# A change to a kernel

A Trainium2 kernel in Tile for eight cores. Each change is traced through the code before it is run; then its result is given, and at the end why.

## The inputs

From the reference program:

~~~python
D_MODEL = 1024
BATCH = 1
SEQ = 512
DEPTH = 1
HEAD_DIM = 64
ATT_Q_HEADS = 8
ATT_KV_HEADS = 2
ATT_GROUP = ATT_Q_HEADS // ATT_KV_HEADS
WINDOW = 128
ROPE_THETA = 10000.0
SGU_HEADS = 8
SGU_CHUNK = 128
ATT_WIDTH = ATT_Q_HEADS * HEAD_DIM
KV_WIDTH = ATT_KV_HEADS * HEAD_DIM
SGU_WIDTH = SGU_HEADS * HEAD_DIM
MIX_WIDTH = ATT_WIDTH + SGU_WIDTH
IN_COLS = ATT_WIDTH + 2 * KV_WIDTH + 2 * SGU_WIDTH
SPLITS = (ATT_WIDTH, ATT_WIDTH + KV_WIDTH, ATT_WIDTH + 2 * KV_WIDTH,
          ATT_WIDTH + 2 * KV_WIDTH + SGU_WIDTH)
PEER_HEADS = 8
PEER_N_KEYS = 128
PEER_N_EXPERTS = PEER_N_KEYS * PEER_N_KEYS
PEER_TOPK = 16
PEER_QDIM = 256
PEER_TOKEN_BLOCK = 128
EPS = 1e-6
kernel_name = "hybrid_sgu_swa_sink_peer_block"
_drawn_inputs = setup_float32
def setup_float32(seed: int = 0) -> dict:
    key = jax.random.key(0)
    ks = jax.random.split(key, 24)
    f32 = jnp.float32
    L, D = DEPTH, D_MODEL
    nrm = lambda k, shape, s: jax.random.normal(k, shape, f32) * s
    gain = lambda k, shape: 1.0 + 0.05 * jax.random.normal(k, shape, f32)
    return {
        "x": jax.random.normal(ks[0], (BATCH, SEQ, D), f32),
        "c": jax.random.normal(ks[1], (BATCH, D), f32),
        "w_ada": nrm(ks[2], (L, D, 6 * D), 0.5 * D ** -0.5),
        "b_ada": nrm(ks[3], (L, 6 * D), 0.02),
        "g_pre_mix": gain(ks[4], (L, D)),
        "g_post_mix": gain(ks[5], (L, D)),
        "g_pre_ffn": gain(ks[6], (L, D)),
        "g_post_ffn": gain(ks[7], (L, D)),
        "w_in": nrm(ks[8], (L, D, IN_COLS), D ** -0.5),
        "w_s": nrm(ks[9], (L, SGU_HEADS, SGU_CHUNK, SGU_CHUNK), SGU_CHUNK ** -0.5),
        "b_s": 1.0 + nrm(ks[10], (L, SGU_HEADS, SGU_CHUNK), 0.02),
        "sgu_ln_g": gain(ks[11], (L, SGU_HEADS, HEAD_DIM)),
        "sgu_ln_b": nrm(ks[12], (L, SGU_HEADS, HEAD_DIM), 0.02),
        "sinks": nrm(ks[13], (L, ATT_Q_HEADS), 0.5),
        "g_att_out": gain(ks[14], (L, ATT_WIDTH)),
        "g_sgu_out": gain(ks[15], (L, SGU_WIDTH)),
        "w_out": nrm(ks[16], (L, MIX_WIDTH, D), MIX_WIDTH ** -0.5),
        "w_query": nrm(ks[17], (L, D, PEER_HEADS * PEER_QDIM), D ** -0.5),
        "sub_keys": nrm(ks[18], (L, PEER_HEADS, 2, PEER_N_KEYS, PEER_QDIM // 2), (PEER_QDIM // 2) ** -0.5),
        "expert_down": nrm(ks[19], (L, PEER_N_EXPERTS, D), D ** -0.5),
        "expert_up": nrm(ks[20], (L, PEER_N_EXPERTS, D), PEER_HEADS ** -0.5),
    }
def setup_float32(seed=0):
    import zlib
    import numpy as np
    out = dict(_drawn_inputs(seed))
    spreads = {}
    factors = {'g_post_ffn': 4.131, 'b_s': 3.058, 'sgu_ln_b': 3.895, 'sinks': 7.413}
    for name, (base, spread) in spreads.items():
        noise = np.random.default_rng([zlib.crc32(name.encode()), seed]).standard_normal(out[name].shape)
        drawn = base * np.exp(spread * noise) if base else spread * noise
        out[name] = __import__('jax').numpy.asarray(drawn.astype(out[name].dtype))
    for name, factor in factors.items():
        out[name] = (out[name] * factor).astype(out[name].dtype)
    return out
def setup_inputs():
    return {k: jnp.asarray(v).astype(jnp.bfloat16) for k, v in setup_float32(0).items()}
~~~

## The kernel

This version passes the check below.

~~~python
import numpy as np
from contextlib import ExitStack
import concourse.bass as bass
from concourse import mybir
from concourse.kernels.custom_comms.mesh import tile_mesh_allgather_device, tile_mesh_alltoall_device
BF = mybir.dt.bfloat16
F32 = mybir.dt.float32
F16 = mybir.dt.float16
U32 = mybir.dt.uint32
ALU = mybir.AluOpType
AF = mybir.ActivationFunctionType
AX = mybir.AxisListType
ET = mybir.EngineType
GRP = [list(range(8))]
EPS = 1e-6
def input_shard_spec():
    e = ("core_a", "core_b", "hbm")
    return {
        "w_ada": (None, e, None),
        "c": (None, e),
        "w_s": (None, e, None, None),
        "b_s": (None, e, None),
        "sgu_ln_g": (None, e, None),
        "sgu_ln_b": (None, e, None),
        "sinks": (None, e),
        "expert_down": (None, e, None),
        "expert_up": (None, e, None),
    }
def _const_f32():
    inv = 10000.0 ** (-np.arange(32, dtype=np.float32) / 32)
    ang = np.arange(512, dtype=np.float32)[:, None] * inv[None, :].astype(np.float32)
    cs = np.stack([np.cos(ang), np.sin(ang)], 1).astype(np.float32)
    return cs.reshape(4, 128, 2, 32).transpose(1, 2, 0, 3).reshape(128, 256)
def _const_bf():
    ident = np.eye(128, dtype=np.float32)
    iota = np.broadcast_to(np.arange(128, dtype=np.float32), (128, 128))
    q = np.arange(128)[:, None]
    k = np.arange(256)[None, :] - 128
    diff = q - k
    valid = (diff >= 0) & (diff < 128)
    m1 = np.where(valid, 0.0, -1e30)
    m0 = np.where(valid & (k >= 0), 0.0, -1e30)
    triu = (np.arange(128)[:, None] <= np.arange(128)[None, :]).astype(np.float32)
    bones = np.zeros((128, 128), np.float32)
    bones[:64, :64] = 1.0 / 512
    bones[64:, 64:] = 1.0 / 512
    ones = np.full((128, 128), 1.0 / 1024, np.float32)
    sel = np.zeros((128, 16), np.float32)
    sel[np.arange(128), np.arange(128) % 16] = 1.0
    return np.concatenate([ident, iota, triu, bones, ones, sel, m0, m1, m1], axis=1)
def kernel(tc, ins, outs):
    with tc.manual_schedule(engines={ET.PE, ET.Activation, ET.DVE, ET.SP}):
        _body(tc, ins, outs)
def _body(tc, ins, outs):
    import ml_dtypes
    nc = tc.nc
    V, S, P, T = nc.vector, nc.scalar, nc.gpsimd, nc.tensor
    SP = nc.sync
    cf_d = nc.inline_tensor(_const_f32(), name="cf_tab")
    cb_d = nc.inline_tensor(_const_bf().astype(ml_dtypes.bfloat16), name="cb_tab")
    e1d = nc.dram_tensor("e1d", [8, 64, 128], F32)
    NM2 = 10
    NW4 = 24
    with ExitStack() as ctx:
        cp = ctx.enter_context(tc.sbuf_pool(name="cp", bufs=1))
        wp = ctx.enter_context(tc.sbuf_pool(name="wp", bufs=1))
        pt = ctx.enter_context(tc.psum_pool(name="pt", bufs=2))
        pb = ctx.enter_context(tc.psum_pool(name="pb", bufs=2))
        mctx = ExitStack()
        pm = mctx.enter_context(tc.psum_pool(name="pm", bufs=1))
        def w4(shape, dt, name):
            return wp.tile(shape, dt, name=name, tag="w4", bufs=NW4)
        def m2(shape, dt, name):
            return wp.tile(shape, dt, name=name, tag="m2", bufs=NM2)
        def m1_(shape, dt, name):
            return wp.tile(shape, dt, name=name, tag="m1", bufs=7)
        def bank(shape, dt=F32, name="bk"):
            return pb.tile(shape, dt, name=name, tag="b")
        def tbank(shape, dt=F32, name="tk"):
            return pt.tile(shape, dt, name=name, tag="t")
        gtile = cp.tile([1, 16], F32, name="gtile")
        gate_n = [0]
        def gate(src):
            j = gate_n[0]
            gate_n[0] += 1
            SP.dma_start(out=gtile[0:1, j:j + 1], in_=src)
        pid = SP.partition_id()
        vpid = V.partition_id()
        NCB = 128 * 5 + 16 + 768
        rows = cp.tile([96, 128], BF, name="rows")
        cb = cp.tile([128, NCB], BF, name="cb")
        cf = cp.tile([128, 256], F32, name="cf")
        wadv = ins["w_ada"][0]
        P.dma_start(out=cb[:, 0:656], in_=cb_d[:, 0:656])
        P.dma_start(out=rows[0:48, :], in_=ins["b_ada"][0].rearrange("(r c) -> r c", c=128))
        cpt = cp.tile([128, 1], BF, name="cpt")
        S.dma_start(out=cpt[:], in_=ins["c"][0].unsqueeze(1))
        wada1 = w4([128, 2048], BF, "wada1")
        S.dma_start(out=wada1[:], in_=wadv[:, 0:2048])
        xall = wp.tile([128, 4, 1024], BF, name="xall", tag="xall", bufs=1)
        for hf in range(2):
            S.dma_start(out=xall[:, 2 * hf:2 * hf + 2], in_=ins["x"][0].rearrange("(b p) d -> p b d", p=128)[:, 2 * hf:2 * hf + 2])
        xt = [xall[:, b] for b in range(4)]
        win = wp.tile([128, 8, 320], BF, name="win")
        wv = ins["w_in"][0].rearrange("(k p) c -> p k c", p=128)
        def ld_win(j, b):
            off = (pid // 4) * 64 + b if j in (1, 2) else pid * 64 + b
            SP.dma_start(out=win[:, :, j * 64:(j + 1) * 64], in_=wv[:, :, bass.ds(off, 64)])
        for i, nm in enumerate(("g_pre_mix", "g_post_mix", "g_pre_ffn", "g_post_ffn")):
            P.dma_start(out=rows[48 + 8 * i:56 + 8 * i, :], in_=ins[nm][0].rearrange("(r c) -> r c", c=128))
        P.dma_start(out=rows[80:88, 0:64], in_=ins["g_att_out"][0].rearrange("(r c) -> r c", c=64))
        P.dma_start(out=rows[80:88, 64:128], in_=ins["g_sgu_out"][0].rearrange("(r c) -> r c", c=64))
        identb = cb[:, 0:128]
        iota = cb[:, 128:256]
        triu = cb[:, 256:384]
        bones = cb[:, 384:512]
        onesb = cb[:, 512:640]
        sel16 = cb[:, 640:656]
        masks = [cb[:, 656:1168], cb[:, 912:1424]]
        epst = cp.tile([128, 1], F32, name="epst")
        mh = cp.tile([128, 4], F32, name="mh")
        dm = cp.tile([128, 2], F32, name="dm")
        V.memset(epst[:], EPS)
        V.memset(mh[:], -0.5)
        V.memset(dm[:, 0:1], 1.0)
        kT = wp.tile([64, 5, 128], F16, name="kT")
        V.memset(kT[:, 0, :], 0.0)
        def preload(func):
            S.activation(dm[:, 1:2], dm[:, 0:1], func)
        wz = cp.tile([128, 512], BF, name="wz")
        V.memset(wz[:], 0.0)
        def warm(n, where=None):
            t = (where or bank)([128, 512], name="warm")
            for _ in range(n):
                T.matmul(t[:], lhsT=wz[:, 0:128], rhs=wz[:], start=True, stop=True)
        ce = cp.tile([128, 1], F32, name="ce")
        ca = cp.tile([128, 1], F32, name="ca")
        cc = cp.tile([128, 2], F16, name="cc")
        preload(AF.Exp)
        S.activation(ce[:], cpt[:], AF.Exp, scale=-1.0)
        preload(AF.Gelu)
        V.tensor_scalar(ce[:], ce[:], 1.0, None, op0=ALU.add)
        V.reciprocal(ce[:], ce[:])
        V.tensor_tensor(out=ca[:], in0=ce[:], in1=cpt[:], op=ALU.mult)
        V.tensor_copy(cc[:, 0:1], ca[:])
        V.tensor_tensor(out=cc[:, 1:2], in0=ca[:], in1=cc[:, 0:1], op=ALU.subtract)
        def ada(w, n, nm):
            pm_ = tbank([128, n, 2], name="pmod" + nm)
            for f in range(n):
                T.matmul(pm_[:, f, :], lhsT=w[f // 16][:, f % 16 * 128:(f % 16 + 1) * 128], rhs=cc[:], start=True, stop=True)
            mine = cp.tile([128, n], F32, name="mymod" + nm)
            V.tensor_reduce(mine[:], pm_[:], axis=AX.X, op=ALU.add)
            allm = cp.tile([128, 8, n], F32, name="modg" + nm)
            tile_mesh_allgather_device(tc, allm[:], mine[:], "R P F -> S P R F", replica_groups=GRP, stream="ada" + nm)
            return allm, mine
        modg1, mine1 = ada([wada1], 16, "1")
        warm(7)
        gate(mine1[0:1, 0:1])
        for j, b in ((0, 0), (1, 512), (2, 640), (3, 768), (4, 1280)):
            ld_win(j, b)
        SP.dma_start(out=cf[:], in_=cf_d[:])
        SP.dma_start(out=cb[:, 656:1424], in_=cb_d[:, 656:1424])
        wsn = cp.tile([128, 128], BF, name="wsn")
        SP.dma_start(out=wsn[:], in_=ins["w_s"][0, 0])
        bs_b = cp.tile([128, 1], BF, name="bs_b")
        SP.dma_start(out=bs_b[:], in_=ins["b_s"][0, 0].unsqueeze(1))
        lng = cp.tile([128, 64], BF, name="lng")
        lnb = cp.tile([128, 64], BF, name="lnb")
        snk_b = cp.tile([128, 1], BF, name="snk_b")
        SP.dma_start(out=lng[:], in_=ins["sgu_ln_g"][0].to_broadcast([128, 64]))
        SP.dma_start(out=lnb[:], in_=ins["sgu_ln_b"][0].to_broadcast([128, 64]))
        SP.dma_start(out=snk_b[:], in_=ins["sinks"][:, :].to_broadcast([128, 1]))
        edv = ins["expert_down"][0].rearrange("(i j) d -> j i d", j=128)
        ed_st = {}
        def ld_ed(i2):
            ed_st[i2] = w4([128, 2, 1024], BF, f"ed{i2}")
            for a in range(2):
                SP.dma_start(out=ed_st[i2][:, a, :], in_=edv[:, 2 * i2 + a, :])
        edT = {}
        fillq = list(range(16))
        def fill(n, eng, where=None):
            for _ in range(n):
                i = fillq.pop(0)
                if i % 2 == 0:
                    edT[i // 2] = w4([128, 2, 8, 128], BF, f"edT{i // 2}")
                p8 = (where or (tbank if i % 2 else bank))([128, 8, 128], BF, name=f"pe{i}")
                for k in range(8):
                    T.transpose(p8[:, k, :], ed_st[i // 2][:, i % 2, k * 128:(k + 1) * 128], identb)
                d = edT[i // 2][:, i % 2]
                if eng == "V":
                    V.tensor_copy(d, p8[:])
                elif eng == "S":
                    S.copy(d, p8[:])
                else:
                    late.append((d, p8))
        late = []
        def evac():
            for d, p8 in late:
                S.copy(d, p8[:])
            late.clear()
        def xbank(shape, dt=F32, name="xk"):
            return pm.tile(shape, dt, name=name, tag="fx", bufs=2)
        wada2 = []
        for q in range(2):
            t = w4([128, 2048], BF, f"wada2{q}")
            SP.dma_start(out=t[:], in_=wadv[:, 2048 + q * 2048:4096 + q * 2048])
            wada2.append(t)
        ld_ed(0)
        ld_ed(1)
        ld_ed(2)
        ld_ed(3)
        wo = []
        def ld_wo(h2_):
            t = w4([128, 2, 1024], BF, f"wo{h2_}")
            for a in range(2):
                SP.dma_start(out=t[a * 64:(a + 1) * 64, :, :],
                             in_=ins["w_out"][0][a * 512 + h2_ * 128:a * 512 + h2_ * 128 + 128, :].rearrange("(h p) d -> p h d", p=64))
            wo.append(t)
        ld_wo(0)
        ld_wo(1)
        xT = []
        for half in range(2):
            xT.append(w4([128, 4, 512], BF, f"xT{half}"))
        ss = cp.tile([128, 4], F32, name="ss")
        identf = cp.tile([128, 128], F32, name="identf")
        identh = cp.tile([128, 128], F16, name="identh")
        ii = cp.tile([128, 64], F32, name="ii")
        junk = m2([128, 1024], BF, "junk")
        vT = cp.tile([128, 88], F32, name="vT")
        def rowsT():
            ps = tbank([128, 88], BF, name="pv")
            T.transpose(ps[:], rows[0:88, :], identb[0:88, 0:88])
            V.tensor_copy(vT[:], ps[:])
        def xblock(b):
            S.activation(junk[:], xt[b], AF.Square, accum_out=ss[:, b:b + 1])
            p8 = tbank([128, 8, 128], BF, name=f"px{b}")
            for k in range(8):
                T.transpose(p8[:, k, :], xt[b][:, k * 128:(k + 1) * 128], identb)
            for hf in range(2):
                (S.copy if b == 3 else V.tensor_copy)(xT[hf][:, :, b * 128:(b + 1) * 128], p8[:, hf * 4:hf * 4 + 4, :])
        xblock(0)
        xblock(1)
        rowsT()
        warm(3)
        gpm, gqm, gpf, gqf, gout = (vT[:, 48 + 8 * i:56 + 8 * i] for i in range(5))
        mod1 = cp.tile([128, 16], F32, name="mod1")
        V.tensor_reduce(mod1[:], modg1[:].rearrange("p r f -> p f r"), axis=AX.X, op=ALU.add)
        V.tensor_tensor(out=mod1[:], in0=mod1[:], in1=vT[:, 0:16], op=ALU.add)
        sh1, sc1 = mod1[:, 0:8], mod1[:, 8:16]
        a1 = cp.tile([128, 8], F32, name="a1")
        V.scalar_tensor_tensor(a1[:], sc1, 1.0, gpm, op0=ALU.add, op1=ALU.mult)
        shh = cp.tile([128, 8, 2], F16, name="shh")
        V.tensor_copy(shh[:], sh1.unsqueeze(2).to_broadcast([128, 8, 2]))
        xblock(2)
        xblock(3)
        msq = cp.tile([128, 4], F32, name="msq")
        r = cp.tile([128, 4], F32, name="r")
        V.tensor_scalar(msq[:], ss[:], 1.0 / 1024, EPS, op0=ALU.mult, op1=ALU.add)
        P.tensor_tensor(out=r[:], in0=msq[:], in1=mh[:], op=ALU.pow)
        ctr = cp.tile([128, 4, 32], F32, name="ctr")
        strr = cp.tile([128, 4, 32], F32, name="strr")
        P.tensor_tensor(out=ctr[:], in0=cf[:, 0:128].rearrange("p (b f) -> p b f", b=4), in1=r[:].unsqueeze(2).to_broadcast([128, 4, 32]), op=ALU.mult)
        P.tensor_tensor(out=strr[:], in0=cf[:, 128:256].rearrange("p (b f) -> p b f", b=4), in1=r[:].unsqueeze(2).to_broadcast([128, 4, 32]), op=ALU.mult)
        wd = wp.tile([128, 8, 320], F16, name="wd")
        for k in range(8):
            if k in (2, 5):
                S.activation(wd[:, k, :], win[:, k, :], AF.Copy, scale=a1[:, k:k + 1])
            else:
                V.tensor_scalar(wd[:, k, :], win[:, k, :], a1[:, k:k + 1], None, op0=ALU.mult)
        rin = cp.tile([128, 4], F32, name="rin")
        rin2 = cp.tile([128, 4, 2], F16, name="rin2")
        V.tensor_tensor(out=rin[:], in0=msq[:], in1=r[:], op=ALU.mult)
        V.tensor_copy(identh[:], identb)
        V.tensor_copy(rin2[:, :, 0], rin[:])
        V.tensor_tensor(out=rin2[:, :, 1], in0=rin[:], in1=rin2[:, :, 0], op=ALU.subtract)
        V.tensor_copy(identf[:], identb)
        V.tensor_tensor(out=ii[:], in0=identb[:, 0:64], in1=identb[:, 64:128], op=ALU.add)
        bs = cp.tile([128, 1], F32, name="bs")
        V.tensor_copy(bs[:], bs_b[:])
        ppq = xbank([128, 4, 128], name="ppq")
        ppv = pm.tile([128, 2, 512], F32, name="ppv")
        def pv_(b):
            return ppv[:, b // 2, b % 2 * 192:b % 2 * 192 + 192]
        warm(2)
        pbias = bank([2, 320], name="pbias")
        for k in range(8):
            T.matmul(pbias[:], lhsT=shh[:, k, :], rhs=win[:, k, :], start=(k == 0), stop=(k == 7))
        bias2 = cp.tile([2, 320], F16, name="bias2")
        S.copy(bias2[:], pbias[:])
        prr = bank([2, 4, 128], F16, name="prr")
        rrow = cp.tile([2, 4, 128], F16, name="rrow")
        for k in range(8):
            for b in range(4):
                T.matmul(ppq[:, b, :], lhsT=xT[k // 4][:, k % 4, b * 128:(b + 1) * 128], rhs=wd[:, k, 0:128], start=(k == 0 and b == 0), stop=False)
            if k == 5:
                for b in range(4):
                    T.transpose(prr[:, b, :], rin2[:, b, :], identh[:])
                V.tensor_copy(rrow[:], prr[:])
        for b in range(4):
            T.matmul(ppq[:, b, :], lhsT=rrow[:, b, :], rhs=bias2[:, 0:128], start=False, stop=(b == 3))
        p1 = xbank([128, 128], BF, name="pws")
        T.transpose(p1[:], wsn[:], identb)
        psc = []
        for pr in range(2):
            t = bank([128, 2, 256], name=f"psc{pr}")
            psc.append(t)
            T.matmul(t[:].rearrange("p a k -> p (a k)"), lhsT=identb, rhs=masks[pr], start=True, stop=False)
        t1 = m2([128, 4, 4, 32], F32, "t1")
        t2 = m2([128, 4, 4, 32], F32, "t2")
        qk16 = m1_([128, 4, 128], F16, "qk16")
        def cw_(t, n):
            return t[:].unsqueeze(2).to_broadcast([128, 4, n, 32])
        pq4 = ppq[:].rearrange("p b (g f) -> p b g f", f=32)
        t1a = t1[:].rearrange("p b (h a) f -> p b h a f", h=2)
        t2a = t2[:].rearrange("p b (h a) f -> p b h a f", h=2)
        qka = qk16[:].rearrange("p b (h a f) -> p b h a f", h=2, a=2)
        V.tensor_tensor(out=t1[:], in0=pq4, in1=cw_(ctr, 4), op=ALU.mult)
        V.tensor_tensor(out=t2[:], in0=pq4, in1=cw_(strr, 4), op=ALU.mult)
        V.tensor_tensor(out=qka[:, :, :, 0, :], in0=t1a[:, :, :, 0, :], in1=t2a[:, :, :, 1, :], op=ALU.subtract)
        V.tensor_tensor(out=qka[:, :, :, 1, :], in0=t1a[:, :, :, 1, :], in1=t2a[:, :, :, 0, :], op=ALU.add)
        uv = m2([128, 4, 128], F32, "uv")
        v16 = m1_([128, 4, 64], F16, "v16")
        for k in range(5):
            for b in range(4):
                T.matmul(pv_(b), lhsT=xT[k // 4][:, k % 4, b * 128:(b + 1) * 128], rhs=wd[:, k, 128:320], start=(k == 0 and b % 2 == 0), stop=False)
        pqk = [tbank([64, 4, 128], F16, name=f"pqk{a}") for a in range(2)]
        for a in range(2):
            for b in range(4):
                T.transpose(pqk[a][:, b, :], qk16[:, b, a * 64:(a + 1) * 64], identh[:])
        qT = m1_([64, 4, 128], F16, "qT")
        S.activation(qT[:], pqk[0][:], AF.Copy, scale=0.125)
        V.tensor_copy(kT[:, 1:5, :], pqk[1][:])
        wsT = cp.tile([128, 128], BF, name="wsT")
        V.tensor_tensor(out=wsT[:], in0=p1[:], in1=triu, op=ALU.mult)
        for k in range(5, 8):
            for b in range(4):
                T.matmul(pv_(b), lhsT=xT[k // 4][:, k % 4, b * 128:(b + 1) * 128], rhs=wd[:, k, 128:320], start=(k == 0 and b % 2 == 0), stop=False)
        for b in range(4):
            T.matmul(pv_(b), lhsT=rrow[:, b, :], rhs=bias2[:, 128:320], start=False, stop=(b % 2 == 1))
        for b in range(4):
            S.activation(uv[:, b, :], pv_(b)[:, 64:192], AF.Gelu, scale=r[:, b:b + 1])
        preload(AF.Exp)
        snk = cp.tile([128, 1], F32, name="snk")
        V.tensor_copy(snk[:], snk_b[:])
        p16 = m2([128, 4, 256], F16, "p16")
        den = cp.tile([128, 4], F32, name="den")
        negm = cp.tile([128, 4], F32, name="negm")
        mx = cp.tile([128, 4], F32, name="mx")
        for pr in range(2):
            for a in range(2):
                b = pr * 2 + a
                T.matmul(psc[pr][:, a, :], lhsT=qT[:, b, :], rhs=kT[:, b:b + 2, :].rearrange("p a b -> p (a b)"), start=False, stop=(a == 1))
        for pr in range(2):
            if pr:
                mv = cp.tile([128, 4, 2], F32, name="mv")
                bst = cp.tile([128, 4, 6], F32, name="bst")
                for b in range(4):
                    V.bn_stats(bst[:, b, :], uv[:, b, 64:128])
                for b in range(4):
                    V.bn_aggr(mv[:, b, :], bst[:, b, :])
                rs = cp.tile([128, 4], F32, name="rs")
                V.tensor_scalar(rs[:], mv[:, :, 1], EPS, None, op0=ALU.add)
                P.tensor_tensor(out=rs[:], in0=rs[:], in1=mh[:], op=ALU.pow)
                modg2, mine2 = ada(wada2, 32, "2")
                gate(mine2[0:1, 0:1])
                for h2_ in range(2, 4):
                    ld_wo(h2_)
            V.tensor_reduce(mx[:, 2 * pr:2 * pr + 2], psc[pr][:], axis=AX.X, op=ALU.max)
            V.tensor_scalar(negm[:, 2 * pr:2 * pr + 2], mx[:, 2 * pr:2 * pr + 2], snk[:], -1.0, op0=ALU.max, op1=ALU.mult)
            for a in range(2):
                b = pr * 2 + a
                S.activation(p16[:, b, :], psc[pr][:, a, :], AF.Exp, bias=negm[:, b:b + 1], accum_out=den[:, b:b + 1])
        V.tensor_tensor(out=v16[:].rearrange("p (g b) c -> p g b c", g=2), in0=ppv[:, :, 0:384].rearrange("p g (b c) -> p g b c", b=2)[:, :, :, 0:64],
                        in1=r[:].rearrange("p (g b) -> p g b", g=2).unsqueeze(3).to_broadcast([128, 2, 2, 64]), op=ALU.mult)
        sk_e = cp.tile([128, 4], F32, name="sk_e")
        S.activation(sk_e[:], negm[:], AF.Exp, bias=snk[:])
        fill(2, "late", xbank)
        vn = m1_([128, 4, 64], F32, "vn")
        vn16 = m1_([128, 4, 64], F16, "vn16")
        rden = cp.tile([128, 4], F32, name="rden")
        ppt = [bank([128, 4, 128], F16, name=f"ppt{a}") for a in range(2)]
        for b in range(4):
            for a in range(2):
                if b == 0 and a == 0:
                    continue
                T.transpose(ppt[b // 2][:, b % 2 * 2 + a, :], p16[:, b, a * 128:(a + 1) * 128], identh[:])
        pT = m2([128, 8, 128], F16, "pT")
        V.tensor_copy(pT[:, 1:4, :], ppt[0][:, 1:4, :])
        S.copy(pT[:, 4:8, :], ppt[1][:])
        evac()
        for E, bb in ((V, (0, 1)), (P, (2, 3))):
            h_ = slice(bb[0], bb[1] + 1)
            for b in bb:
                E.tensor_scalar(vn[:, b, :], uv[:, b, 64:128], mv[:, b, 0:1], rs[:, b:b + 1], op0=ALU.subtract, op1=ALU.mult)
            E.tensor_tensor(out=vn[:, h_], in0=vn[:, h_], in1=lng[:].unsqueeze(1).to_broadcast([128, 2, 64]), op=ALU.mult)
            E.tensor_tensor(out=vn16[:, h_], in0=vn[:, h_], in1=lnb[:].unsqueeze(1).to_broadcast([128, 2, 64]), op=ALU.add)
        V.tensor_tensor(out=rden[:], in0=den[:], in1=sk_e[:], op=ALU.add)
        V.reciprocal(rden[:], rden[:])
        patt = bank([128, 4, 64], name="patt")
        for b in range(4):
            T.matmul(patt[:, b, :], lhsT=pT[:, 2 * b + 1, :], rhs=v16[:, b, :], start=True, stop=(b == 0))
            if b:
                T.matmul(patt[:, b, :], lhsT=pT[:, 2 * b, :], rhs=v16[:, b - 1, :], start=False, stop=True)
        pmx = tbank([128, 4, 64], name="pmx")
        T.matmul(pmx[:].rearrange("p a b -> p (a b)"), lhsT=wsT[:], rhs=vn16[:].rearrange("p a b -> p (a b)"), start=True, stop=True)
        as_ = m2([128, 4, 128], F32, "as_")
        V.scalar_tensor_tensor(as_[:, :, 64:128], pmx[:], bs[:], uv[:, :, 0:64], op0=ALU.add, op1=ALU.mult)
        V.tensor_tensor(out=as_[:, :, 0:64], in0=patt[:], in1=rden[:].unsqueeze(2).to_broadcast([128, 4, 64]), op=ALU.mult)
        ysend = m2([128, 8, 64], F32, "ysend")
        for hf in range(2):
            pas = bank([128, 2, 128], name=f"pas{hf}")
            for b in range(2):
                T.transpose(pas[:, b, :], as_[:, 2 * hf + b, :], identf[:])
            (V.tensor_copy if hf else S.copy)(ysend[:].rearrange("p s (b t) -> p s b t", b=4)[:, :, 2 * hf:2 * hf + 2], pas[:].rearrange("p b (s t) -> p s b t", s=8))
        preload(AF.Sqrt)
        yT = m2([128, 8, 64], F32, "yT")
        tile_mesh_alltoall_device(tc, yT[:], ysend[:], replica_groups=GRP, stream="mix")
        mctx.close()
        pc = ctx.enter_context(tc.psum_pool(name="pc", bufs=4))
        def cbank(shape, dt=F32, name="bk"):
            return pc.tile(shape, dt, name=name, tag="c")
        gate(ysend[0:1, 0, 0:1])
        wq = []
        wqv = ins["w_query"][0].rearrange("(k p) c -> p k c", p=128)
        def ld_wq(k):
            t = w4([128, 2048], BF, f"wq{k}")
            for a in range(2):
                SP.dma_start(out=t[:, a * 1024:(a + 1) * 1024], in_=wqv[:, k, a * 1024:(a + 1) * 1024])
            wq.append(t)
        ld_ed(4)
        ld_ed(5)
        for k in range(8):
            ld_wq(k)
        def vp(out, in0, in1, op):
            for E, k in ((V, slice(0, 6)), (P, slice(6, 8))):
                E.tensor_tensor(out=out[:, k], in0=in0[:, k], in1=in1[:, k], op=op)
        def bc(v, w=64):
            return v.unsqueeze(2).to_broadcast([128, 8, w])
        def norm_sq(src, name, w=64):
            sq = wp.tile([128, 8, w], BF, name="sq" + name, tag="sq", bufs=2)
            S.activation(sq[:], src, AF.Square)
            return sq
        def norm_sum(sq, ones_l, name, w=64):
            pss = tbank([128, w], name="pss" + name)
            for k in range(8):
                T.matmul(pss[:], lhsT=ones_l, rhs=sq[:, k, :], start=(k == 0), stop=(k == 7))
            rt = cp.tile([128, w], F32, name="rt" + name)
            S.activation(rt[:], pss[:], AF.Sqrt, bias=epst[:])
            V.reciprocal(rt[:], rt[:])
            return rt[:].unsqueeze(1).to_broadcast([128, 8, w])
        warm(1, cbank)
        fill(2, "V")
        sq = norm_sq(yT[:], "y")
        yg = m2([128, 8, 64], F32, "yg")
        vp(yg, yT, bc(gout), ALU.mult)
        rr = norm_sum(sq, bones, "y")
        yh = m1_([128, 8, 64], F16, "yh")
        vp(yh, yg, rr, ALU.mult)
        mod2 = cp.tile([128, 32], F32, name="mod2")
        V.tensor_reduce(mod2[:], modg2[:].rearrange("p r f -> p f r"), axis=AX.X, op=ALU.add)
        V.tensor_tensor(out=mod2[:], in0=mod2[:], in1=vT[:, 16:48], op=ALU.add)
        gt1, sh2, sc2, gt2 = (mod2[:, 8 * i:8 * i + 8] for i in range(4))
        a2 = cp.tile([128, 8], F32, name="a2")
        V.scalar_tensor_tensor(a2[:], sc2, 1.0, gpf, op0=ALU.add, op1=ALU.mult)
        gg1 = cp.tile([128, 8], F32, name="gg1")
        V.tensor_tensor(out=gg1[:], in0=gt1, in1=gqm, op=ALU.mult)
        gg2 = cp.tile([128, 8], F32, name="gg2")
        V.tensor_tensor(out=gg2[:], in0=gt2, in1=gqf, op=ALU.mult)
        xoT = cp.tile([128, 8, 64], F32, name="xoT")
        for half in range(2):
            V.tensor_copy(xoT[:, half * 4:half * 4 + 4, :].rearrange("p k (b t) -> p k b t", b=4),
                          xT[half][:].rearrange("p k (b q) -> p k b q", b=4)[:, :, :, bass.ds(vpid * 16, 16)])
        fill(2, "S", cbank)
        fill(1, "late", cbank)
        pw = []
        sq = wp.tile([128, 8, 64], BF, name="sqw", tag="sq", bufs=2)
        y1 = m2([128, 8, 64], F32, "y1")
        for g in range(2):
            pw.append(cbank([128, 4, 64], name=f"pw{g}"))
            for d4 in range(4):
                dc = g * 4 + d4
                for h in range(8):
                    T.matmul(pw[g][:, d4, :], lhsT=wo[h // 2][:, h % 2, dc * 128:(dc + 1) * 128], rhs=yh[:, h, :], start=(h == 0), stop=(h == 7))
            S.activation(sq[:, g * 4:g * 4 + 4], pw[g][:], AF.Square)
        for g in range(2):
            V.tensor_tensor(out=y1[:, g * 4:g * 4 + 4], in0=pw[g][:], in1=gg1[:, g * 4:g * 4 + 4].unsqueeze(2).to_broadcast([128, 4, 64]), op=ALU.mult)
        rr = norm_sum(sq, onesb, "w")
        evac()
        fill(1, "S", cbank)
        warm(5)
        vp(y1, y1, rr, ALU.mult)
        x1 = m2([128, 8, 64], F32, "x1")
        vp(x1, y1, xoT, ALU.add)
        sq = norm_sq(x1[:], "x")
        h2 = m2([128, 8, 64], F32, "h2")
        vp(h2, x1, bc(a2[:]), ALU.mult)
        rr = norm_sum(sq, onesb, "x")
        fill(2, "S", cbank)
        fill(2, "S", tbank)
        warm(1)
        vp(h2, h2, rr, ALU.mult)
        h2h = m1_([128, 8, 64], F16, "h2h")
        h2l = m1_([128, 8, 64], F16, "h2l")
        vp(h2h, h2, bc(sh2), ALU.add)
        h2a = wp.tile([128, 8, 512], F16, name="h2a", tag="xall", bufs=1)
        tile_mesh_allgather_device(tc, h2a[:], h2h[:].rearrange("p a b -> p (a b)"), "R P F -> S P R F", replica_groups=GRP, stream="h2")
        V.tensor_tensor(out=h2[:], in0=h2[:], in1=bc(sh2), op=ALU.add)
        V.tensor_tensor(out=h2l[:], in0=h2[:], in1=h2h[:], op=ALU.subtract)
        preload(AF.Gelu)
        gate(h2h[0:1, 0, 0:2].bitcast(F32))
        sk = w4([128, 16, 128], BF, "sk")
        SP.dma_start(out=sk[:], in_=ins["sub_keys"][0].rearrange("h p n d -> (h p n) d").rearrange("(q r) d -> q r d", r=16))
        ld_ed(6)
        ld_ed(7)
        pq = [bank([128, 8, 64], name=f"pq{g}") for g in range(2)]
        def qk_(k, part):
            for hp in range(16):
                T.matmul(pq[hp // 8][:, hp % 8, :], lhsT=wq[k][:, hp * 128:(hp + 1) * 128], rhs=part[:, k, :],
                         start=(k == 0 and part is h2h and hp % 8 == 0), stop=(k == 7 and part is h2l and hp % 8 == 7))
        AT = wp.tile([128, 16, 512], BF, name="AT")
        def expA(i):
            pa = cbank([128, 512], name=f"pa{i}")
            for k in range(8):
                T.matmul(pa[:].rearrange("p (r t) -> p r t", r=8), lhsT=edT[i // 2][:, i % 2, k, :], rhs=h2a[:, :, k * 64:(k + 1) * 64], start=(k == 0), stop=(k == 7))
            S.activation(AT[:, i, :], pa[:], AF.Gelu)
        for ks in ((0, 1, 2, 3), (4, 5), (6, 7)):
            for part in (h2h, h2l):
                for k in ks:
                    qk_(k, part)
        expA(0)
        skT = wp.tile([128, 16, 128], BF, name="skT")
        for g in range(2):
            p8 = tbank([128, 8, 128], BF, name=f"psk{g}")
            for k in range(8):
                T.transpose(p8[:, k, :], sk[:, g * 8 + k, :], identb)
            S.copy(skT[:].rearrange("p h (a r) -> p r (h a)", r=16)[:, g * 8:(g + 1) * 8, :], p8[:])
        qh = m2([128, 16, 64], F16, "qh")
        ql = m2([128, 16, 64], F16, "ql")
        sS = wp.tile([128, 4, 2, 128], F32, name="sS")
        for g in range(2):
            V.tensor_copy(qh[:, g * 8:(g + 1) * 8, :], pq[g][:])
            V.tensor_tensor(out=ql[:, g * 8:(g + 1) * 8, :], in0=pq[g][:], in1=qh[:, g * 8:(g + 1) * 8, :], op=ALU.subtract)
        expA(1)
        for g in range(2):
            pS = tbank([128, 2, 2, 128], name=f"pS{g}")
            for tl in range(2):
                for hh in range(2):
                    h = 2 * (2 * g + tl) + hh
                    for p in range(2):
                        T.matmul(pS[hh * 64:(hh + 1) * 64, tl, p, :], lhsT=qh[:, 2 * h + p, :], rhs=skT[:, 2 * h + p, :], start=True, stop=False)
                        T.matmul(pS[hh * 64:(hh + 1) * 64, tl, p, :], lhsT=ql[:, 2 * h + p, :], rhs=skT[:, 2 * h + p, :], start=False, stop=True)
            V.tensor_copy(sS[:, 2 * g:2 * g + 2], pS[:])
        eu = []
        euv = ins["expert_up"][0].rearrange("(i j) d -> j i d", j=128)
        def ld_eu(i2):
            t = w4([128, 2, 1024], BF, f"eu{i2}")
            SP.dma_start(out=t[:], in_=euv[:, 2 * i2:2 * i2 + 2, :])
            eu.append(t)
        m0 = cp.tile([128, 4, 16], F32, name="m0")
        m1 = cp.tile([128, 4, 16], F32, name="m1")
        ix = cp.tile([128, 4, 16], U32, name="ix")
        nm1 = cp.tile([128, 4], F32, name="nm1")
        s2 = m2([128, 4, 128], F32, "s2")
        e1s = m2([128, 4, 128], F32, "e1s")
        for tl in range(4):
            V.max(m1[:, tl, 0:8], sS[:, tl, 1, :])
        V.tensor_scalar(nm1[:], m1[:, :, 0], -1.0, None, op0=ALU.mult)
        for tl in range(4):
            S.activation(e1s[:, tl, :], sS[:, tl, 1, :], AF.Exp, bias=nm1[:, tl:tl + 1])
        ld_eu(0)
        ld_eu(1)
        for hh in range(2):
            SP.dma_start(out=e1d[hh * 4:hh * 4 + 4].rearrange("l t n -> t l n"), in_=e1s[hh * 64:hh * 64 + 64])
        e1b = {}
        def ld_e1b(c):
            for u in range(2):
                e1b[c, u] = wp.tile([128, 8, 128], F32, name=f"e1b{c}{u}", tag="e1b", bufs=4)
                SP.dma_start(out=e1b[c, u][:], in_=e1d[:, c * 16 + u * 8:c * 16 + u * 8 + 8, :].rearrange("a t n -> a (t n)").unsqueeze(1).to_broadcast([8, 16, 1024]))
        ld_e1b(0)
        ld_e1b(1)
        for i2 in range(2, 8):
            ld_eu(i2)
        for tl in range(4):
            V.match_replace(s2[:, tl, :], m1[:, tl, 0:8], sS[:, tl, 1, :], -1e30)
            V.max(m1[:, tl, 8:16], s2[:, tl, :])
        for i in range(2, 7):
            expA(i)
        for tl in range(4):
            V.max(m0[:, tl, 0:8], sS[:, tl, 0, :])
        for tl in range(4):
            V.match_replace(s2[:, tl, :], m0[:, tl, 0:8], sS[:, tl, 0, :], -1e30)
        for tl in range(4):
            V.max(m0[:, tl, 8:16], s2[:, tl, :])
        for tl in range(4):
            V.max_index(ix[:, tl, 0:8], m0[:, tl, 0:8], sS[:, tl, 0, :])
        for tl in range(4):
            V.max_index(ix[:, tl, 8:16], m0[:, tl, 8:16], s2[:, tl, :])
        m0s = cp.tile([128, 4, 16], F32, name="m0s")
        m1s = cp.tile([128, 4, 16], F32, name="m1s")
        V.tensor_tensor(out=m0s[:], in0=m0[:], in1=m0[:, :, 0:1].to_broadcast([128, 4, 16]), op=ALU.subtract)
        V.tensor_tensor(out=m1s[:], in0=m1[:], in1=m1[:, :, 0:1].to_broadcast([128, 4, 16]), op=ALU.subtract)
        cand = cp.tile([128, 4, 54], F32, name="cand")
        off = 0
        for a, b, n in ((0, 1, 16), (1, 2, 8), (2, 4, 5), (4, 8, 3), (8, 16, 1)):
            sz = (b - a) * n
            V.tensor_tensor(out=cand[:, :, off:off + sz].rearrange("p t (a n) -> p t a n", n=n),
                            in0=m0s[:, :, a:b].unsqueeze(3).to_broadcast([128, 4, b - a, n]),
                            in1=m1s[:, :, 0:n].unsqueeze(2).to_broadcast([128, 4, b - a, n]), op=ALU.add)
            off += sz
        ctop = cp.tile([128, 4, 24], F32, name="ctop")
        cw = cp.tile([128, 4, 54], F32, name="cw")
        for tl in range(4):
            V.max(ctop[:, tl, 0:8], cand[:, tl, :])
        for tl in range(4):
            V.match_replace(cw[:, tl, :], ctop[:, tl, 0:8], cand[:, tl, :], -1e30)
        for tl in range(4):
            V.max(ctop[:, tl, 8:16], cw[:, tl, :])
        for tl in range(4):
            V.match_replace(cw[:, tl, :], ctop[:, tl, 8:16], cw[:, tl, :], -1e30)
        for tl in range(4):
            V.max(ctop[:, tl, 16:24], cw[:, tl, :])
        q3 = cp.tile([128, 3, 4, 16], F32, name="q3")
        pre = cp.tile([128, 3, 4, 16], F32, name="pre")
        mid = cp.tile([128, 4], F32, name="mid")
        V.tensor_tensor(out=mid[:], in0=ctop[:, :, 15], in1=ctop[:, :, 16], op=ALU.add)
        V.tensor_copy(pre[:, 1], ctop[:, :, 0:16])
        V.scalar_tensor_tensor(pre[:, 0], mid[:].unsqueeze(2).to_broadcast([128, 4, 16]), 0.5, m0s[:], op0=ALU.mult, op1=ALU.subtract)
        V.tensor_copy(pre[:, 2], m0s[:])
        V.scalar_tensor_tensor(pre[:, 0], m1s[:, :, 15:16].to_broadcast([128, 4, 16]), 1.0 + 1e-5, pre[:, 0], op0=ALU.mult, op1=ALU.max)
        V.tensor_copy(q3[:, 2], ix[:])
        ex = cp.tile([128, 3, 4, 16], F32, name="ex")
        S.activation(ex[:], pre[:], AF.Exp)
        preload(AF.Gelu)
        zz = cp.tile([128, 4], F32, name="zz")
        V.tensor_reduce(zz[:], ex[:, 1], axis=AX.X, op=ALU.add)
        V.tensor_copy(q3[:, 0], ex[:, 0])
        V.reciprocal(zz[:], zz[:])
        V.tensor_tensor(out=q3[:, 1], in0=ex[:, 2], in1=zz[:].unsqueeze(2).to_broadcast([128, 4, 16]), op=ALU.mult)
        for i in range(7, 9):
            expA(i)
        ptk = tbank([128, 3, 64], name="ptk")
        for a in range(3):
            for hh in range(2):
                q = slice(hh * 64, hh * 64 + 64)
                T.matmul(ptk[q, a, :], lhsT=q3[q, a].rearrange("p t k -> p (t k)"), rhs=ii[q, :], start=True, stop=True)
        tk = cp.tile([128, 3, 64], F32, name="tkT")
        V.tensor_copy(tk[:], ptk[:])
        fill(len(fillq), "S")
        Rt, oht, grt = {}, {}, {}
        def gate_ops(c):
            Rt[c] = w4([128, 16, 128], BF, f"R{c}")
            oht[c] = w4([128, 16, 128], BF, f"oh{c}")
            for t in range(16):
                tt = c * 16 + t
                V.scalar_tensor_tensor(Rt[c][:, t, :], e1b[c, t // 8][:, t % 8, :], tk[:, 0, tt:tt + 1], e1b[c, t // 8][:, t % 8, :], op0=ALU.is_ge, op1=ALU.mult)
                (P if t % 2 else V).tensor_scalar(oht[c][:, t, :], iota, tk[:, 2, tt:tt + 1], tk[:, 1, tt:tt + 1], op0=ALU.is_equal, op1=ALU.mult)
        gst = {}
        def gate_mm(c, q4):
            if q4 == 0:
                gst[c] = w4([128, 8, 16, 16], BF, f"gs{c}")
            gs = gst[c]
            pg = bank([128, 4, 128], name=f"pg{c}{q4}")
            for t in range(4):
                T.matmul(pg[:, t, :], lhsT=Rt[c][:, q4 * 4 + t, :], rhs=oht[c][:, q4 * 4 + t, :], start=True, stop=True)
            S.copy(gs[:].rearrange("p s i t -> p (s i) t")[:, :, q4 * 4:q4 * 4 + 4], pg[:].rearrange("p t i -> p i t"))
            if q4 == 3:
                grt[c] = w4([128, 8, 16, 16], BF, f"gr{c}")
                tile_mesh_alltoall_device(tc, grt[c][:].rearrange("p s i t -> p s (i t)"), gs[:].rearrange("p s i t -> p s (i t)"), replica_groups=GRP, stream=f"g{c % 2}")
        gat, yrt, y2t, obt, rrt, sqt, pzt, oat = {}, {}, {}, {}, {}, {}, {}, {}
        def ga_op(c):
            gat[c] = w4([128, 16, 8, 16], BF, f"ga{c}")
            for u in range(2 if c == 0 else 1):
                v = slice(u * 8, u * 8 + 8) if c == 0 else slice(0, 16)
                V.tensor_tensor(out=gat[c][:, v], in0=grt[c][:].rearrange("p r i t -> p i r t")[:, v],
                                in1=AT[:].rearrange("p i (r t) -> p i r t", r=8)[:, v, :, c * 16:(c + 1) * 16], op=ALU.mult)
        def experts(c, hooks):
            cuts = (0, 512, 1024) if c < 3 else (0, 512, 768, 1024)
            py = [cbank([128, cuts[q + 1] - cuts[q]], name=f"py{c}{q}") for q in range(len(cuts) - 1)]
            yb = m2([128, 1024], BF, f"yb{c}")
            yrt[c] = m2([128, 1024], BF, f"yr{c}")
            def mm_(i, hf):
                T.matmul(py[hf][:], lhsT=gat[c][:, i].rearrange("p r t -> p (r t)"), rhs=eu[i // 2][:, i % 2, cuts[hf]:cuts[hf + 1]],
                         start=(i == 0), stop=(i == 15))
            if c < 3:
                for i in range(16):
                    mm_(i, 0)
                    mm_(i, 1)
                    if i in hooks:
                        hooks[i]()
                S.copy(yb[:, 0:512], py[0][:])
                S.copy(yb[:, 512:1024], py[1][:])
                tile_mesh_alltoall_device(tc, yrt[c][:], yb[:], "R (S t) d -> S (R t) d", replica_groups=GRP, stream=f"y{c % 2}")
            else:
                for q in range(3):
                    h_ = slice(cuts[q], cuts[q + 1])
                    for i in range(16):
                        mm_(i, q)
                        if i == 15:
                            S.copy(yb[:, h_], py[q][:])
                            tile_mesh_alltoall_device(tc, yrt[c][:, h_], yb[:, h_], "R (S t) d -> S (R t) d", replica_groups=GRP, stream=f"y{(1, 0, 2)[q]}")
                        if (q, i) in hooks:
                            hooks[q, i]()
        def fin1(c):
            pz = tbank([128, 8, 16], name=f"pz{c}")
            pzt[c] = pz
            for dc in range(8):
                T.matmul(pz[:, dc, :], lhsT=yrt[c][:, dc * 128:(dc + 1) * 128], rhs=sel16, start=True, stop=True)
            sqt[c] = norm_sq(pz[:], f"f{c}", 16)
            y2t[c] = wp.tile([128, 8, 16], F32, name=f"y2{c}", tag="y2", bufs=2)
            V.tensor_tensor(out=y2t[c][:], in0=pz[:], in1=bc(gg2[:], 16), op=ALU.mult)
        def fin2(c):
            rr = norm_sum(sqt[c], onesb, f"f{c}", 16)
            V.tensor_tensor(out=y2t[c][:], in0=y2t[c][:], in1=rr, op=ALU.mult)
            ob = wp.tile([128, 2, 16, 4], BF, name=f"ob{c}", tag="ob", bufs=2)
            V.tensor_tensor(out=ob[:].rearrange("p u t k -> p k u t"), in0=y2t[c][:].rearrange("p (k u) t -> p k u t", u=2),
                            in1=x1[:, :, c * 16:(c + 1) * 16].rearrange("p (k u) t -> p k u t", u=2), op=ALU.add)
            obt[c] = ob
        def send(c, obr):
            oat[c] = w4([64, 8, 256], BF, f"oa{c}")
            tile_mesh_allgather_device(tc, oat[c][:], obr[:].rearrange("p u e -> p (u e)"), "R P F -> S P R F", replica_groups=GRP, stream=f"o{c % 2}")
            SP.dma_start(out=outs[0][0, c * 128:(c + 1) * 128, :].rearrange("(r t) (k e) -> (t k) r e", r=8, e=256), in_=oat[c][:])
        def fin3(c):
            po = tbank([64, 2, 128], BF, name=f"po{c}")
            for u in range(2):
                T.transpose(po[:, u, :], obt[c][:, u].rearrange("p t k -> p (t k)"), identb)
            obr = wp.tile([64, 2, 128], BF, name=f"obr{c}", tag="sq", bufs=2)
            V.tensor_copy(obr[:], po[:])
            send(c, obr)
        x1r = []
        def x1rows():
            t = m1_([128, 2, 16, 4], F32, "x1p")
            P.tensor_copy(t[:].rearrange("p u t k -> p k u t"), x1[:, :, 48:64].rearrange("p (k u) t -> p k u t", u=2))
            px = tbank([64, 2, 128], name="px1")
            for u in range(2):
                T.transpose(px[:, u, :], t[:, u].rearrange("p t k -> p (t k)"), identf[:])
            x1r.append(m1_([64, 2, 128], F32, "x1r"))
            S.copy(x1r[0][:], px[:])
        last = {}
        def fin_part(q):
            if q == 0:
                last["pz"] = tbank([128, 8, 16], name="pz3")
                last["sq"] = wp.tile([128, 8, 16, 4], BF, name="sqf3", tag="sq", bufs=2)
                last["u"] = wp.tile([128, 2, 16, 4], F32, name="y23", tag="y2", bufs=2)
            pz, sq, u_ = last["pz"], last["sq"], last["u"]
            ks = slice((0, 4, 6)[q], (4, 6, 8)[q])
            n = ks.stop - ks.start
            for dc in range(ks.start, ks.stop):
                T.matmul(pz[:, dc, :], lhsT=yrt[3][:, dc * 128:(dc + 1) * 128], rhs=sel16, start=True, stop=True)
            S.activation(sq[:, ks], pz[:, ks].unsqueeze(3).to_broadcast([128, n, 16, 4]), AF.Square)
            V.tensor_tensor(out=u_[:, :, :, ks.start // 2:ks.stop // 2].rearrange("p u t k -> p k u t"), in0=pz[:, ks].rearrange("p (k u) t -> p k u t", u=2),
                            in1=gg2[:, ks].rearrange("p (k u) -> p k u", u=2).unsqueeze(3).to_broadcast([128, n // 2, 2, 16]), op=ALU.mult)
        def fin_last():
            fin_part(2)
            sq, u_ = last["sq"], last["u"]
            pss = bank([64, 1], name="pssf3")
            for k in range(8):
                T.matmul(pss[:], lhsT=sq[:, k].rearrange("p t k -> p (t k)"), rhs=onesb[:, 0:1], start=(k == 0), stop=(k == 7))
            pu = cbank([64, 2, 128], name="pu")
            for u in range(2):
                T.transpose(pu[:, u, :], u_[:, u].rearrange("p t k -> p (t k)"), identf[:])
            rt = cp.tile([64, 1], F32, name="rtf3")
            S.activation(rt[:], pss[:], AF.Sqrt, bias=epst[0:64])
            V.reciprocal(rt[:], rt[:])
            obr = wp.tile([64, 2, 128], BF, name="obr3", tag="sq", bufs=2)
            V.scalar_tensor_tensor(obr[:], pu[:], rt[:, 0:1], x1r[0][:], op0=ALU.mult, op1=ALU.add)
            oa = w4([64, 8, 256], BF, "oa3")
            for g in range(2):
                h_ = slice(g * 32, g * 32 + 32)
                tile_mesh_allgather_device(tc, oa[h_], obr[h_].rearrange("p u e -> p (u e)"), "R P F -> S P R F", replica_groups=GRP, stream=f"o{1 + g}")
            for g in range(2):
                h_ = slice(g * 32, g * 32 + 32)
                (S if g else SP).dma_start(out=outs[0][0, 384:512, :].rearrange("(r t) (k e) -> (t k) r e", r=8, e=256)[h_], in_=oa[h_])
        def mm(c):
            return {2 * q + 1: (lambda q=q: gate_mm(c, q)) for q in range(4)}
        def fins(**k):
            return {int(i[1:]): (lambda f=f: f[0](f[1])) for i, f in k.items()}
        gate_ops(0)
        for i in range(9, 12):
            expA(i)
        gate_mm(0, 0)
        gate_mm(0, 1)
        expA(12)
        gate_mm(0, 2)
        gate_mm(0, 3)
        gate_ops(1)
        ld_e1b(2)
        for i in range(13, 16):
            expA(i)
        ga_op(0)
        gate_ops(2)
        ld_e1b(3)
        experts(0, {**mm(1), **{9 + 2 * q: (lambda q=q: gate_mm(2, q)) for q in range(4)}})
        preload(AF.Sqrt)
        ga_op(1)
        gate_ops(3)
        ga_op(2)
        experts(1, {8: lambda: fin1(0), 9: lambda: gate_mm(3, 0), 10: lambda: fin2(0), 11: lambda: gate_mm(3, 1),
                    12: lambda: gate_mm(3, 2), 13: lambda: fin3(0), 14: lambda: gate_mm(3, 3)})
        experts(2, {2: lambda: ga_op(3), 4: lambda: x1rows(), 8: lambda: fin1(1), 10: lambda: fin2(1), 13: lambda: fin3(1)})
        experts(3, {(1, 1): lambda: fin1(2), (1, 5): lambda: fin2(2), (1, 11): lambda: fin_part(0), (2, 1): lambda: fin3(2), (2, 13): lambda: fin_part(1)})
        fin_last()
~~~

## The check

Each version is built for the chip and then run in the instruction-level simulator with its race detector on. The run must end, and the outputs must be finite and agree with the reference within bounds. A version can fail by a data race, a semaphore race, a deadlock, NaN or inf, wrong values, a read of memory that it has not written, or a refusal by the build. The simulator fills memory that was never written with NaN and refuses most reads of bytes that still belong to an earlier tile. Tile gives a tile its slot at its first write; tiles of one tag take their slots in the order in which the code first writes them, while other ready work may be reordered; a deadlock over slots is found when the kernel is built.

## Change 1, to the kernel above

~~~diff
--- before.py
+++ after.py
@@ -298,13 +298,6 @@
                 V.tensor_copy(rrow[:], prr[:])
         for b in range(4):
             T.matmul(ppq[:, b, :], lhsT=rrow[:, b, :], rhs=bias2[:, 0:128], start=False, stop=(b == 3))
-        p1 = xbank([128, 128], BF, name="pws")
-        T.transpose(p1[:], wsn[:], identb)
-        psc = []
-        for pr in range(2):
-            t = bank([128, 2, 256], name=f"psc{pr}")
-            psc.append(t)
-            T.matmul(t[:].rearrange("p a k -> p (a k)"), lhsT=identb, rhs=masks[pr], start=True, stop=False)
         t1 = m2([128, 4, 4, 32], F32, "t1")
         t2 = m2([128, 4, 4, 32], F32, "t2")
         qk16 = m1_([128, 4, 128], F16, "qk16")
@@ -320,7 +313,7 @@
         V.tensor_tensor(out=qka[:, :, :, 1, :], in0=t1a[:, :, :, 1, :], in1=t2a[:, :, :, 0, :], op=ALU.add)
         uv = m2([128, 4, 128], F32, "uv")
         v16 = m1_([128, 4, 64], F16, "v16")
-        for k in range(5):
+        for k in range(6):
             for b in range(4):
                 T.matmul(pv_(b), lhsT=xT[k // 4][:, k % 4, b * 128:(b + 1) * 128], rhs=wd[:, k, 128:320], start=(k == 0 and b % 2 == 0), stop=False)
         pqk = [tbank([64, 4, 128], F16, name=f"pqk{a}") for a in range(2)]
@@ -330,9 +323,7 @@
         qT = m1_([64, 4, 128], F16, "qT")
         S.activation(qT[:], pqk[0][:], AF.Copy, scale=0.125)
         V.tensor_copy(kT[:, 1:5, :], pqk[1][:])
-        wsT = cp.tile([128, 128], BF, name="wsT")
-        V.tensor_tensor(out=wsT[:], in0=p1[:], in1=triu, op=ALU.mult)
-        for k in range(5, 8):
+        for k in range(6, 8):
             for b in range(4):
                 T.matmul(pv_(b), lhsT=xT[k // 4][:, k % 4, b * 128:(b + 1) * 128], rhs=wd[:, k, 128:320], start=(k == 0 and b % 2 == 0), stop=False)
         for b in range(4):
@@ -340,6 +331,11 @@
         for b in range(4):
             S.activation(uv[:, b, :], pv_(b)[:, 64:192], AF.Gelu, scale=r[:, b:b + 1])
         preload(AF.Exp)
+        psc = []
+        for pr in range(2):
+            t = bank([128, 2, 256], name=f"psc{pr}")
+            psc.append(t)
+            T.matmul(t[:].rearrange("p a k -> p (a k)"), lhsT=identb, rhs=masks[pr], start=True, stop=False)
         snk = cp.tile([128, 1], F32, name="snk")
         V.tensor_copy(snk[:], snk_b[:])
         p16 = m2([128, 4, 256], F16, "p16")
@@ -370,6 +366,8 @@
             for a in range(2):
                 b = pr * 2 + a
                 S.activation(p16[:, b, :], psc[pr][:, a, :], AF.Exp, bias=negm[:, b:b + 1], accum_out=den[:, b:b + 1])
+        p1 = xbank([128, 128], BF, name="pws")
+        T.transpose(p1[:], wsn[:], identb)
         V.tensor_tensor(out=v16[:].rearrange("p (g b) c -> p g b c", g=2), in0=ppv[:, :, 0:384].rearrange("p g (b c) -> p g b c", b=2)[:, :, :, 0:64],
                         in1=r[:].rearrange("p (g b) -> p g b", g=2).unsqueeze(3).to_broadcast([128, 2, 2, 64]), op=ALU.mult)
         sk_e = cp.tile([128, 4], F32, name="sk_e")
@@ -388,12 +386,15 @@
         V.tensor_copy(pT[:, 1:4, :], ppt[0][:, 1:4, :])
         S.copy(pT[:, 4:8, :], ppt[1][:])
         evac()
-        for E, bb in ((V, (0, 1)), (P, (2, 3))):
-            h_ = slice(bb[0], bb[1] + 1)
+        for E, bb in ((V, (0, 1, 2)), (P, (3,))):
+            h_ = slice(bb[0], bb[-1] + 1)
+            n = len(bb)
             for b in bb:
                 E.tensor_scalar(vn[:, b, :], uv[:, b, 64:128], mv[:, b, 0:1], rs[:, b:b + 1], op0=ALU.subtract, op1=ALU.mult)
-            E.tensor_tensor(out=vn[:, h_], in0=vn[:, h_], in1=lng[:].unsqueeze(1).to_broadcast([128, 2, 64]), op=ALU.mult)
-            E.tensor_tensor(out=vn16[:, h_], in0=vn[:, h_], in1=lnb[:].unsqueeze(1).to_broadcast([128, 2, 64]), op=ALU.add)
+            E.tensor_tensor(out=vn[:, h_], in0=vn[:, h_], in1=lng[:].unsqueeze(1).to_broadcast([128, n, 64]), op=ALU.mult)
+            E.tensor_tensor(out=vn16[:, h_], in0=vn[:, h_], in1=lnb[:].unsqueeze(1).to_broadcast([128, n, 64]), op=ALU.add)
+        wsT = cp.tile([128, 128], BF, name="wsT")
+        V.tensor_tensor(out=wsT[:], in0=p1[:], in1=triu, op=ALU.mult)
         V.tensor_tensor(out=rden[:], in0=den[:], in1=sk_e[:], op=ALU.add)
         V.reciprocal(rden[:], rden[:])
         patt = bank([128, 4, 64], name="patt")
@@ -404,8 +405,10 @@
         pmx = tbank([128, 4, 64], name="pmx")
         T.matmul(pmx[:].rearrange("p a b -> p (a b)"), lhsT=wsT[:], rhs=vn16[:].rearrange("p a b -> p (a b)"), start=True, stop=True)
         as_ = m2([128, 4, 128], F32, "as_")
-        V.scalar_tensor_tensor(as_[:, :, 64:128], pmx[:], bs[:], uv[:, :, 0:64], op0=ALU.add, op1=ALU.mult)
-        V.tensor_tensor(out=as_[:, :, 0:64], in0=patt[:], in1=rden[:].unsqueeze(2).to_broadcast([128, 4, 64]), op=ALU.mult)
+        for hf in range(2):
+            h_ = slice(2 * hf, 2 * hf + 2)
+            V.tensor_tensor(out=as_[:, h_, 0:64], in0=patt[:, h_], in1=rden[:, h_].unsqueeze(2).to_broadcast([128, 2, 64]), op=ALU.mult)
+            V.scalar_tensor_tensor(as_[:, h_, 64:128], pmx[:, h_], bs[:], uv[:, h_, 0:64], op0=ALU.add, op1=ALU.mult)
         ysend = m2([128, 8, 64], F32, "ysend")
         for hf in range(2):
             pas = bank([128, 2, 128], name=f"pas{hf}")
~~~

### Trace

1. The diff, hunk by hunk.
 - Hunk 1 removes `p1` (tag `fx` of `pm`, `bufs=2`) and its PE transpose, and the two `psc` tiles (tag `b` of `pb`, `bufs=2`) with their mask matmuls, from after the `ppq` matmuls.
 - Hunk 2 changes the first `pv_` loop from `range(5)` to `range(6)`.
 - Hunk 3 removes the `wsT` multiply that read `p1`, and the second `pv_` loop becomes `range(6, 8)`.
 - Hunk 4 puts the `psc` block after `preload(AF.Exp)`.
 - Hunk 5 puts `p1` and its transpose after the softmax loop, before the `v16` multiply.
 - Hunk 6 splits the LayerNorm as blocks 0-2 on V and 3 on P, with width `n`, and puts the `wsT` multiply after it, behind `evac()`.
 - Hunk 7 writes `as_` in two halves, with the patt product first.

2. Hunks 2 and 3: is every contraction step still done once? The first loop runs k = 0..5 and the second k = 6, 7. `wd[:, 5, :]` now comes from S, and is read a little earlier, by a tile whose writer stands above. `start=(k == 0 and b % 2 == 0)` fires only in the first loop, for b = 0 and b = 2, one per bank of `ppv`. The closing `rrow` matmuls still set `stop` at b = 1 and 3. Eight steps in all, so the sums are unchanged.

3. Hunk 4: does tag `b` still rotate? Tiles of tag `b` around here are `pbias`, `prr`, `psc0`, `psc1`, `ppt0`, `ppt1`, `patt`, `pas0`, `pas1`. No `bank` call lies between the old and new places of `psc`, since `pqk` uses `tbank`. The order of first writes is the same. `psc0` needs `pbias` read by `S.copy(bias2[:], pbias[:])` and `psc1` needs `prr` read by `V.tensor_copy(rrow[:], prr[:])`, both far above. Each mask matmul has `start=True` over the full 2 KiB bank, and the two score matmuls follow with `start=False`. Per the Trainium skill's PSUM page, the first clears the bank's bits and sets them on its columns, so the scores add to the mask. This hunk is sound.

4. Hunk 6, arithmetic. V trip: bb = (0, 1, 2), `h_` = 0:3, n = 3, operands [128, 3, 64] against the broadcasts [128, 3, 64]. P trip: bb = (3,), `h_` = 3:4, n = 1, [128, 1, 64]. All four blocks are written, disjointly. The P operands `vn`, `vn16`, `uv`, `mv`, `rs`, `lng`, `lnb` are SBUF, so the PSUM ban on that engine is not touched. Shapes agree.

5. Hunk 7. hf = 0 writes blocks 0-1 and hf = 1 blocks 2-3, of columns 0:64 and 64:128. Each instruction has one PSUM tensor input, `patt` or `pmx`, with `rden`/`uv` in SBUF and `bs` as pointer scalar. All of `as_` is written before `pas` reads it. `wsT` is written before the `pmx` matmul in the code, so its reader has a writer. Nothing is lost here.

6. Hunk 5 with the slots of `fx`. Tiles of this tag come only from `xbank`: `ppq`, `pws`, then the two of `fill(2, "late", xbank)`, which are `pe0` and `pe1`. The first-write order is still `ppq`, `pws`, `pe0`, `pe1`; two slots.
 - `ppq` takes one slot. Its readers are the `t1` and `t2` multiplies on V, long done.
 - `pws` takes the other when `T.transpose(p1[:], wsn[:], identb)` runs.
 - `pe0` takes the slot that `ppq` left.
 - `pe1` needs a slot that either `pws` or `pe0` gives up.
 In the old text the `wsT` multiply stood before the fill, so `pws` was free by then. Who frees one now?

7. Candidate one: `pws` is freed by `V.tensor_tensor(out=wsT[:], in0=p1[:], in1=triu, op=ALU.mult)`. On V this now stands after `V.tensor_copy(pT[:, 1:4, :], ppt[0][:, 1:4, :])` and after the V half of the LayerNorm. That copy needs `ppt[0]`, written by `T.transpose(ppt[b // 2][...], p16[...], identh[:])`. On PE those transposes stand after the fill, thus after the eight transposes of `pe1`.

8. Candidate two: `pe0` is freed by its copy. The call has eng "late", so the branch is `late.append((d, p8))`, and the copy is `S.copy(d, p8[:])` inside `evac()`. On S, `evac()` comes after `S.copy(pT[:, 4:8, :], ppt[1][:])`, which needs `ppt[1]`, whose transposes also stand behind `pe1` on PE.

9. Can the engines step around this? `tc.manual_schedule(engines={ET.PE, ET.Activation, ET.DVE, ET.SP})` names PE, DVE and Activation, the three engines of the circle, and its name says that their order is the written one. Its body is not printed. With the written order, the circle is: PE at `pe1`'s first transpose waits for a slot; V's `wsT` or S's `evac` copy would free it; both sit behind copies of `ppt`; `ppt` sits behind `pe1` on PE. The PSUM page of the Trainium skill states that matmuls start and complete in program order and that the V and S queues are strict FIFO.

10. Could the Pool engine break it? P is not among the listed engines and may move, but its instructions read neither `p1` nor `pe0`. Does `mctx.close()` help? It comes after the alltoall, far later. Is there a third `fx` slot? `tag="fx", bufs=2` says no, and `ppv` has its own tag. The circle holds with no relief.

11. Other effects. The late `wsT` before `pmx` would give right values if it ran, and the `v16` multiply reading `ppv` is unmoved, so no value fault competes. No unordered access appears either, since each moved access keeps its tile dependency.

12. Weighing. One fault was found: three `fx` tiles, `pws`, `pe0` and `pe1`, must be live at once in two slots, and both releases depend on PE work queued behind the third. It is met on every schedule that keeps the listed engines in code order, before any instruction result matters, as the slots are assigned at the build. The forecast is a deadlock over the slots of `fx`; the only doubt is whether the listed engines may be reordered after all.

Verdict before the run: it deadlocks (chance of passing: 4 in 100).

### Result

The version deadlocked.

~~~text
concourse.bass_interp.DeadlockException: Deadlock detected!
Tile pe1_550 (needed by I-551, InstMatmult from kernel.py::188) is waiting for a slot of tag 'fx' of pool 'pm' (bufs=2); all of that tag's slots are held by pe0_541, pws_535.
If the tiles on a line above must be live at the same time, raise bufs= for their tag or give some of them another tag.
Core 0, ins I-552, InstMatmult from kernel.py::188 deadlocked waiting for instruction I-551, InstMatmult from kernel.py::188 to start in instruction I-552
Core 0, ins I-553, InstMatmult from kernel.py::188 deadlocked waiting for instruction I-551, InstMatmult from kernel.py::188 to start in instruction I-553
Core 0, ins I-555, InstMatmult from kernel.py::188 deadlocked waiting for instruction I-552, InstMatmult from kernels/tile_own_3
~~~

## Trying a fix

Steps 6 to 9 found this fault: I-551, a transpose of the fill, writes pe1_550, while pws_535 and pe0_541 hold both fx slots of pm (bufs=2). The late wsT multiply is the line at fault; moved before the ppt copies, it frees pws without needing later PE work.

~~~diff
--- before.py
+++ after.py
@@ -369,4 +369,6 @@
         p1 = xbank([128, 128], BF, name="pws")
         T.transpose(p1[:], wsn[:], identb)
+        wsT = cp.tile([128, 128], BF, name="wsT")
+        V.tensor_tensor(out=wsT[:], in0=p1[:], in1=triu, op=ALU.mult)
         V.tensor_tensor(out=v16[:].rearrange("p (g b) c -> p g b c", g=2), in0=ppv[:, :, 0:384].rearrange("p g (b c) -> p g b c", b=2)[:, :, :, 0:64],
                         in1=r[:].rearrange("p (g b) -> p g b", g=2).unsqueeze(3).to_broadcast([128, 2, 2, 64]), op=ALU.mult)
@@ -394,6 +396,4 @@
             E.tensor_tensor(out=vn[:, h_], in0=vn[:, h_], in1=lng[:].unsqueeze(1).to_broadcast([128, n, 64]), op=ALU.mult)
             E.tensor_tensor(out=vn16[:, h_], in0=vn[:, h_], in1=lnb[:].unsqueeze(1).to_broadcast([128, n, 64]), op=ALU.add)
-        wsT = cp.tile([128, 128], BF, name="wsT")
-        V.tensor_tensor(out=wsT[:], in0=p1[:], in1=triu, op=ALU.mult)
         V.tensor_tensor(out=rden[:], in0=den[:], in1=sk_e[:], op=ALU.add)
         V.reciprocal(rden[:], rden[:])
~~~

The multiply now waits only for the p1 transpose, which precedes the fill on PE, and for earlier V work. It frees pws, so pe1 can start, then the ppt transposes, their copies and evac follow. The fx tiles keep their write order and no tile is added. The tag b order and the LayerNorm split look sound. A second fault hidden by the build deadlock remains possible but unlikely. Chance of passing: 93 in 100.

The patched version passed the check.

The pass confirms that freeing `pws` before the fill's second tile ends the deadlock, and no second fault showed; the patched version was not run on a chip. The patch cures the fault. It gives up only the late place of the `wsT` multiply, which now stands on V ahead of the `v16` multiply and the LayerNorm. Directly after the `v16` multiply would also do by the code, but was not run.

## Why change 1 failed

The deciding rule is that the tiles of one tag share its `bufs` slots, and that a slot is freed by the last use of its tile, here by its last reader. It comes from the code and the message. That the listed engines keep the written order rests on `tc.manual_schedule`, whose body is not printed; the message agrees. In the passing kernel `wsT` read `p1` before the fill, and so the slot was free in time.

On a chip. The build stops while the instructions are being ordered, so no program exists and nothing reaches a chip.

The trace in hindsight. The forecast of the deadlock was right, and by the real cause: steps 6 to 8 decided it. In step 2 the word "now" is wrong, since S wrote `wd[:, 5, :]` before the change too (`if k in (2, 5)`), and only its read moved; nothing in the forecast rests on it. Step 9 took the written order from the name of `tc.manual_schedule`, since its body is left out; the result agrees with it for this build. The trace named no second fault, and the pass showed none. The patched version keeps the moves of `psc` and `p1`, the LayerNorm split and the halved `as_` writes, so the findings of steps 3 to 5 agree with the run.

To carry over. When a change moves the last reader of a pool's tile later, in PSUM or SBUF, list the tiles of the same tag first written between its write and that reader, and check that some slot is freed without waiting on work queued behind the tile that needs it.
